# A change to a kernel

A Trainium2 kernel in raw Bass for eight cores. Each change is traced through the code before it is run; then its result is given, and at the end why.

## The inputs

From the reference program:

~~~python
D_MODEL = 1024
BATCH = 1
SEQ = 1024
DEPTH = 1
CHUNK = 64
N_META = 16
N_HEADS = 8
HEAD_DIM = 64
V_HEAD_DIM = 2 * HEAD_DIM
QK_COLS = N_HEADS * 2 * HEAD_DIM
ATTN_WIDTH = N_HEADS * V_HEAD_DIM
ROPE_DIMS = HEAD_DIM // 4
ROPE_THETA = 500000.0
Q_BLOCK = 128
NEG_INF = -1e30
CONV_WIDTH = D_MODEL
CONV_K = 31
SPLIT_IDX = [QK_COLS, 2 * QK_COLS, 2 * QK_COLS + ATTN_WIDTH,
             2 * QK_COLS + ATTN_WIDTH + 2 * CONV_WIDTH]
IN_COLS = 2 * QK_COLS + ATTN_WIDTH + 2 * CONV_WIDTH + 2 * D_MODEL
PEER_HEADS = 8
PEER_KEYS = 128
PEER_N = PEER_KEYS * PEER_KEYS
PEER_DKEY = 256
PEER_TOPK = 16
PEER_TOKEN_BLOCK = 128
LN_EPS = 1e-5
DEEPNORM_ALPHA = (2 * DEPTH) ** 0.25
DEEPNORM_BETA = (8 * DEPTH) ** -0.25
kernel_name = "hybrid_diffattn_conformer_peer_block"
~~~

The reference program's inputs, by name, type and shape, before any split over the cores:

~~~text
x: float32 [1, 1024, 1024]
meta: float32 [16, 1024]
ln_in_g: float32 [1024]
ln_in_b: float32 [1024]
w_in: float32 [1, 1024, 7168]
b_in: float32 [1, 7168]
lambda_q1: float32 [1, 64]
lambda_k1: float32 [1, 64]
lambda_q2: float32 [1, 64]
lambda_k2: float32 [1, 64]
subln_g: float32 [1, 128]
w_attn_proj: float32 [1, 1024, 1024]
dw_kernel: float32 [1, 31, 1024]
dw_bias: float32 [1, 1024]
conv_ln_g: float32 [1, 1024]
conv_ln_b: float32 [1, 1024]
w_conv_proj: float32 [1, 1024, 1024]
b_conv_proj: float32 [1, 1024]
w_out: float32 [1, 1024, 1024]
b_out: float32 [1, 1024]
ln1_g: float32 [1, 1024]
ln1_b: float32 [1, 1024]
peer_wq: float32 [1, 1024, 2048]
peer_subkeys: float32 [1, 8, 2, 128, 128]
peer_u: float32 [1, 16384, 1024]
peer_v: float32 [1, 16384, 1024]
ln2_g: float32 [1, 1024]
ln2_b: float32 [1, 1024]
~~~

## The kernel

This version passes the check below. Parts that the changes do not touch are left out, as marked.

~~~python
import math
import concourse.bass as bass
from concourse import mybir
F32 = mybir.dt.float32
F32R = mybir.dt.float32r
U32 = mybir.dt.uint32
ACT = mybir.ActivationFunctionType
ALU = mybir.AluOpType
AX = mybir.AxisListType
CORES = 8
P = 128
D = 1024
KD = D // P
T = 1024
M = 16
L = T + M
CHUNK = 64
HEADS = 8
HD = 64
ROT = HD // 8
# ... lines 21 to 24 left out
HALF = 4
TILES = T // P + 1
TURNED = HD + 2 * ROT
# ... lines 28 to 36 left out
META = PAD + T
COLS = PAD + L
C_QKV = 0
C_GLU = C_QKV + 12
C_QKV2 = C_GLU + 16
C_FILL = C_QKV2 + 12
FILL_GROUPS = [("gate", 0), ("gate", 1), ("conv", 0), ("gate", 2), ("conv", 1), ("gate", 3)]
C_ATTN = C_FILL + 4 * len(FILL_GROUPS)
C_OUT = C_ATTN + 8
C_QUERY = C_OUT + 8
C_U = C_QUERY + 16
C_V = C_U + 128
CHUNKS = C_V + 128
UGROUPS = 32
SEARCH = 2
PICKS = 29
CANDS = 4 * K + (K - 4) * 4
BATCH = 4
BATCHES = P // BATCH
GATES = [32 + 13 * b // 5 for b in range(BATCHES)]
COEFS = 120
WHOLE = [C_ATTN + x for x in (0, 1, 4, 5)] + [C_OUT + x for x in (4, 5, 6, 7)] + list(range(C_U + SEARCH + 4, C_U + SEARCH + 29))
BATCHES = P // BATCH
RUNS = [0, C_FILL, C_ATTN, C_U, C_V]
SPOTS = [(0, 1, 2, 3, 10, 11, 12), (0, 1, 2, 3, 10, 11, 12, 13, 14, 15),
         (0, 1, 2, 3, 10, 11, 12, 13, 14, 15, 18, 19, 20, 21),
# ... lines 63 to 69 stand in the diff
        self.raw, self.hi, self.lo, self.landed, self.made = [], [], [], [], []
        self.raw_before, self.parts_before = [], []
        last, loads = dict(LENT), {}
        for i in range(CHUNKS):
            use = len([x for x in RUNS if x <= i]) - 1
            r = min(SPOTS[use], key=lambda x: last.get(x, -1))
            h = min(HIGHS[use], key=lambda x: last.get(x, -1))
            self.raw.append(r), self.hi.append(h), self.lo.append(r)
            self.made.append(len([x for x in range(i + 1) if x not in WHOLE]))
            self.raw_before.append(last.get(r))
            self.parts_before.append(last.get(h))
            last[r] = i
            if i not in WHOLE:
                last[h] = i
            loads[r] = loads.get(r, 0) + 1
            self.landed.append(16 * loads[r])
class Chain:
    def __init__(self, eng, sem):
        self.eng, self.sem, self.n = eng, sem, 0
    def mark(self, ins):
        ins.then_inc(self.sem, 1)
        self.n += 1
        return self.n
    def then(self, ins):
        self.eng.wait_ge(self.sem, self.mark(ins))
def row(ap, n=P):
    return ap.rearrange("(o d) -> o d", o=1).to_broadcast([n, ap.shape[0]])
def tile_cols(t):
    if t == TILES - 1:
        return META, M
    return OWN + t * P, P
def encoder_block(nc, A, out):
# ... lines 102 to 108 left out
    X = 512 + 64 * KB
# ... lines 110 to 112 left out
    VA = KT + HALF * L * 4
    hT = place("hT", [P, 2, KD, COLS], X, F32R)
    hT_hi, hT_lo = hT[:, 0, :, :], hT[:, 1, :, :]
    kT = place("kT", [P, HALF, L], KT)
# ... lines 117 to 124 left out
    kmask = place("kmask", [P, L], MK, F32R)
    PR = MK + L * 4
    prob = place("prob", [P, 2, L], PR)
# ... lines 128 to 131 left out
    WT = PR + 2 * L * 4
# ... lines 133 to 144 left out
    cos_cols = place("cos_cols", [P, TILES, TURNED], PR)
    sin_cols = place("sin_cols", [P, TILES, TURNED], PR + TILES * TURNED * 4)
    rope_c = place("rope_c", [P, L], slot_at[13])
    rope_s = place("rope_s", [P, L], slot_at[13] + L * 4)
    k_swap = [place("k_swap0", [P, L], PR), place("k_swap1", [P, L], WT)]
# ... lines 150 to 152 left out
    prod = [place("prod0", [P, 4, P], PR + 5 * KB), place("prod1", [P, 4, P], QT + 4 * KB),
            place("prod2", [P, 4, P], slot_at[13] + 2 * L * 4)]
    mask_raw = place("mask_raw", [P, L], QT + 2 * KB)
# ... lines 156 to 159 left out
    cd = [beside(f"cd{f}", KD + 4 + f) for f in range(2)]
    v_bias = [beside(f"v_bias{f}", KD + 6 + f) for f in range(2)]
# ... lines 162 to 168 left out
    ln1_g, ln1_b, out_bias = ([beside(f"{x}{f}", 2 * i + f) for f in range(2)]
                              for i, x in enumerate(("ln1_g", "ln1_b", "out_bias")))
# ... lines 171 to 223 left out
    metaT = small("metaT", [P, KD, 3 * M], F32R)
# ... lines 225 to 242 left out
    PS = nc.alloc_psum_tensor("ps", [P, 8, BANK], F32)
# ... lines 244 to 246 left out
    qkb_in, vb_in = sem("qkb_in"), sem("vb_in")
# ... lines 248 to 250 left out
    ln_tr, ln_hi, ln_lo = sem("ln_tr"), sem("ln_hi"), sem("ln_lo")
# ... lines 252 to 257 left out
    tab_cols, tab_tr, tab_made = sem("tab_cols"), sem("tab_tr"), sem("tab_made")
# ... lines 259 to 261 left out
    at_s, at_mx, at_ex, at_rr, at_mix = (sem("at_" + x) for x in ("s", "mx", "ex", "rr", "mix"))
    at_rest = sem("at_rest")
    at_tr, at_wt, at_o, at_oev = (sem("at_" + x) for x in ("tr", "wt", "o", "oev"))
    y_tr, y_ev, y_var, y_std, y_hat = (sem("y_" + x) for x in ("tr", "ev", "var", "std", "hat"))
    z_tr, z_s, z_hi, z_lo = (sem("z_" + x) for x in ("tr", "s", "hi", "lo"))
    tgb_in, cdb_in, ga_ev, ga_th = (sem(x) for x in ("tgb_in", "cdb_in", "ga_ev", "ga_th"))
# ... lines 268 to 272 left out
    ln1_in, r_var, r_std, h1_done = (sem(x) for x in ("ln1_in", "r_var", "r_std", "h1_done"))
# ... lines 274 to 287 left out
    def chunk_source(i):
# ... lines 289 to 297 left out
        return A["u"][i - C_U] if i < C_V else A["v"][i - C_V]
# ... lines 299 to 305 left out
    S = [five[:, 0:L], five[:, 5 * BANK - L:5 * BANK]]
    REST = L - 2 * BANK
    KEY_RUNS = [[(0, BANK), (BANK, BANK), (2 * BANK, REST)], [(REST, BANK), (REST + BANK, BANK), (0, REST)]]
    W_AT = [(5, j * P) for j in range(4)] + [(6, P + j * P) for j in range(3)] + [(5, 0), (5, P)]
    W_RUNS = [(0, 4), (4, 3), (7, 2)]
# ... lines 311 to 316 left out
    def half_tiles(bank, f, n=P):
        return PS[:, bank, :].rearrange("p (k c) -> p k c", k=4)[:, :, 0:n]
    LN_ROWS = [P] * 8 + [PAD + M]
    def ln_cols(j):
        if j < TILES - 1:
            return [(0, P, OWN + j * P)]
        return [(0, PAD, 0), (PAD, M, META)]
# ... lines 324 to 342 left out
    def qkv_done(eng, half, u):
# ... lines 344 to 346 left out
        elif u == TILES:
# ... lines 348 to 361 left out
    with nc.Block() as block:
        @block.sync
        def _(sp):
# ... lines 365 to 367 left out
            for i in range(CHUNKS):
# ... lines 369 to 371 left out
                if i == in_values:
                    sp.wait_ge(at_o, HEADS)
# ... lines 374 to 387 left out
        def _(pool):
            for dst, src in ((cos_t[:, :, :], A["rope_cos"]), (sin_t[:, :, :], A["rope_sin"])):
                pool.dma_start(dst, src).then_inc(rope_in, 16)
            for j in range(2, TILES):
# ... lines 392 to 394 left out
                else:
                    pool.dma_start(xin[0:PAD + M, j % 2, :], A["halo_meta"]).then_inc(x_in[j % 2], 16)
                if j == 2:
                    pool.dma_start(q_bias[:, :], row(A["qk_bias"][0, 0:BANK])).then_inc(qkb_in, 16)
            for dst, src in ((mask_raw[:, :], A["kmask"]), (qsel_raw[:, :], A["qsel"])):
                pool.dma_start(dst, src).then_inc(mask_in, 16)
            for dst, src in ((chan[:, :, :], A["chan"]), (taps[:, :, :], A["taps"]), (hmask[:, :], A["hmask"]),
                             (lamv[:, 0, :], row(A["lambda_q1"])), (lamv[:, 1, :], row(A["lambda_k1"])),
                             (lamv[:, 2, :], row(A["lambda_q2"])), (lamv[:, 3, :], row(A["lambda_k2"])),
                             (sub_g[:, 0:1], A["subln_col"]), (iota[:, :], A["iota"])):
                pool.dma_start(dst, src).then_inc(param_in, 16)
            for half in range(2):
                pool.dma_start(k_bias[:, half, :], A["qk_bias"][half, BANK:D].rearrange("(h p) -> p h", p=P),
                               allow_slow_non_contiguous=True).then_inc(kb_in, 16)
            def swap_pairs(half):
                pool.wait_ge(k_clear, half + 1)
                for h in range(HALF):
                    g = half * HALF + h
                    pool.wait_ge(k_ev, g + 1)
                    if h >= 2:
                        pool.wait_ge(k_rope, g - 1)
                    for at in (0, HD):
                        for a, b in ((at, at + ROT), (at + ROT, at)):
                            pool.dma_start(k_swap[h % 2][a:a + ROT, :], kT[b:b + ROT, h, :]).then_inc(swap_in[h % 2], 16)
            swap_pairs(0)
            pool.wait_ge(at_o, HALF)
            pool.dma_start(q_bias[:, :], row(A["qk_bias"][1, 0:BANK])).then_inc(qkb_in, 16)
            swap_pairs(1)
            pool.wait_ge(used, C_FILL)
            def bias_rows(dst, name, halves, count):
# ... lines 425 to 431 stand in the diff
            pool.dma_start(sub[:, :, :], A["subkeys"]).then_inc(sub_in, 16)
        @block.tensor
        def _(pe):
            def three(dst, w_hi, w_lo, x_hi, x_lo, first, last):
                nc.tensor.matmul(dst, w_hi, x_hi, start=first, stop=False)
                nc.tensor.matmul(dst, w_hi, x_lo, start=False, stop=False)
                return nc.tensor.matmul(dst, w_lo, x_hi, start=False, stop=last)
            def project(dst, x_hi, x_lo, first_chunk, quarters=range(4), halves=None):
                for q in quarters:
                    c = first_chunk + q
                    if halves is not None and q % 2 == 0:
                        pe.wait_ge(halves, q // 2 + 1)
                    pe.wait_ge(lo_made, ring.made[c])
                    for e in range(2):
                        k = 2 * q + e
                        w = slice(e * BANK, e * BANK + BANK)
                        ins = three(dst, x_hi[:, k, :], x_lo[:, k, :], hi(c)[:, w], lo(c)[:, w], k == 0, k == KD - 1)
                    ins.then_inc(used, 1)
            def whole(dst, xs, c, first, last):
                pe.wait_ge(raw_in[ring.raw[c]], ring.landed[c])
                for e in range(2):
                    ins = nc.tensor.matmul(dst, xs[e], raw(c)[:, e * BANK:e * BANK + BANK], start=first and e == 0,
                                           stop=last and e == 1)
                ins.then_inc(used, 1)
            def turn_half(src, f, banks, done, count):
# ... lines 457 to 460 left out
                ins.then_inc(count, 1)
            def turn(src, banks, count):
                for f in range(2):
# ... lines 464 to 466 left out
                    ins.then_inc(count, 1)
            def turn_ln(j):
# ... lines 469 to 471 left out
                if j:
                    pe.wait_ge(ln_lo, 2 * j)
# ... lines 474 to 488 left out
            def glu_piece(x):
# ... lines 490 to 493 left out
                elif x:
# ... lines 495 to 508 left out
            def branch_piece(x):
# ... lines 510 to 512 left out
                    pe.wait_ge(at_ex, 4 * HALF)
                elif g and q == 0:
                    pe.wait_ge(ga_ev, g)
                if conv and q == 0:
                    pe.wait_ge(z_lo, 2)
                project(PS[:, fill_bank(g), :], zT_hi if conv else own_hi, zT_lo if conv else own_lo, C_FILL + 4 * g,
                        [q])
            def stacked(bank, k, w_hi, w_lo):
                both, high_rows = metaT[:, k, :], metaT[:, k, 0:M]
                if k == KD - 1:
                    nc.tensor.matmul(PS[0:M, bank, :], high_rows, w_lo, start=False, stop=False)
                ins = nc.tensor.matmul(PS[0:3 * M, bank, :], both, w_hi, start=k == 0, stop=k == KD - 1)
                if k < KD - 1:
                    ins = nc.tensor.matmul(PS[0:M, bank, :], high_rows, w_lo, start=False, stop=False)
                return ins
            def qkv_unit(half, u):
                t = unit_tile(u)
                c0, n = tile_cols(t)
                bank = unit_bank(u)
                first = qkv_first(half) + (0 if u == 0 else 4)
                one = u in (0, TILES)
                if u == 4:
                    pe.wait_ge(q_ev, half + 1)
                elif u > 4:
                    pe.wait_ge(v_ev, half * TILES + u - 4)
# ... lines 538 to 543 stand in the diff
                        if t == TILES - 1:
                            ins = stacked(bank, k, hi(c)[:, w], lo(c)[:, w])
                            continue
                        ins = three(PS[0:n, bank, :], hT_hi[:, k, c0:c0 + n], hT_lo[:, k, c0:c0 + n],
                                    hi(c)[:, w], lo(c)[:, w], k == 0, k == KD - 1)
                    if one:
                        ins.then_inc(used, 1)
                if not one:
                    ins.then_inc(pj, 1)
            def turn_query_rows(half):
                pe.wait_ge(q_rope, half + 1)
                for h in range(HALF):
                    ins = nc.tensor.transpose(PS[:, 4, h * P:h * P + P], q_rows[:, h * P:h * P + P], identity[:, :])
                ins.then_inc(q_tr, 1)
            def turn_tables(u):
                pe.wait_ge(q_turned, 1)
                if u < 8:
                    i, cols = (0, cos_cols) if u == 4 else (1, sin_cols)
                    pe.wait_ge(tab_cols, i + 1)
                    pe.wait_ge(tab_made, i)
                    for t in range(TILES - 1):
                        ins = nc.tensor.transpose(PS[0:TURNED, 4 + t // 4, t % 4 * P:t % 4 * P + P], cols[:, t, :],
                                                  identity[:, :])
# ... lines 567 to 581 stand in the diff
                else:
                    pe.wait_ge(k_ev, half * HALF + h - 1)
                for q in range(4):
                    c = qkv_first(half) + 8 + q
                    if h == 0:
                        pe.wait_ge(lo_made, ring.made[c])
                    for e in range(2):
                        k = 2 * q + e
                        w = slice(e * BANK + h * P, e * BANK + h * P + P)
                        for x, (part, rows) in enumerate(((hi, hT_hi), (hi, hT_lo), (lo, hT_hi))):
                            for i, (c0, n) in enumerate(KEY_BLOCKS):
                                ins = nc.tensor.matmul(PS[:, key_bank(h) + i, 0:n], part(c)[:, w],
                                                       rows[:, k, OWN + c0:OWN + c0 + n],
                                                       start=k == 0 and x == 0, stop=k == KD - 1 and x == 2)
                    if h == HALF - 1:
                        ins.then_inc(used, 1)
                if h < HALF - 1:
                    ins.then_inc(kj, 1)
            def scores(half, h):
                g = half * HALF + h
                def run(m, i, at, last):
                    r = slice(m * HD, m * HD + HD)
                    c, n = KEY_RUNS[m][i]
                    if at == 0:
                        nc.tensor.matmul(S[m][:, c:c + n], qT[r, h, :], kT[r, h, c:c + n], start=True, stop=False)
# ... lines 607 to 622 left out
            def turn_weights(half, h, runs):
                g = half * HALF + h
                if runs[0] == 0:
                    pe.wait_ge(at_mix, g + 1)
                    pe.wait_ge(at_wt, 3 * g)
                    pe.wait_ge(at_oev, g)
                for b in runs:
                    j0, count = W_RUNS[b]
                    if b == 2:
                        pe.wait_ge(at_wt, 3 * g + 1)
                    for j in range(j0, j0 + count):
                        n = P if j < TILES - 1 else M
                        bank, at = W_AT[j]
                        ins = nc.tensor.transpose(PS[0:n, bank, at:at + P], prob[:, 1, j * P:j * P + n],
                                                  identity[:, :])
                    ins.then_inc(at_tr, 1)
            def sum_values(half, h):
                g = half * HALF + h
                for j in range(TILES):
                    if j == 0:
                        pe.wait_ge(at_wt, 3 * g + 2)
                    elif j == W_RUNS[2][0]:
                        pe.wait_ge(at_wt, 3 * g + 3)
                    n = P if j < TILES - 1 else M
                    ins = nc.tensor.matmul(PS[:, 6, 0:P], wT[0:n, j, :], v_sb[0:n, j, h * P:h * P + P],
                                           start=(j == 0), stop=(j == TILES - 1))
                ins.then_inc(at_o, 1)
# ... lines 650 to 656 stand in the diff
                for u in range(TILES + 1):
                    if half == 0 and 1 <= u <= TILES:
                        if u < TILES:
                            turn_ln(u)
                        pe.wait_ge(ln_lo, 2 * u)
                    qkv_unit(half, u)
                    if half == 0 and u in (4, 6, 8):
                        turn_tables(u)
                    if u == 1:
                        turn_query_rows(half)
                for h in range(HALF):
                    key_unit(half, h)
                pe.wait_ge(v_ev, (half + 1) * TILES)
                pe.wait_ge(k_ev, half * HALF + 3)
                if half == 0:
                    pe.wait_ge(mask_made, 2)
                scores(half, 0)
                pe.wait_ge(k_ev, half * HALF + 4)
                if half:
                    pe.wait_ge(conv_done, 2 * (TAPS - 1))
                    turn(y_conv[:, :, :].rearrange("p k t -> p (k t)"), (5, 6), y_tr)
                fill = branch_piece if half else glu_piece
                ahead = AHEAD[half]
                for x in range(ahead):
                    fill(x)
                for h in range(HALF):
# ... lines 683 to 687 left out
                    elif h == 0:
                        pe.wait_ge(y_ev, 2)
                    elif h == 1:
# ... lines 691 to 712 left out
            def early(dst, x_hi, x_lo, first_chunk, first, last):
                for e in range(2):
                    c = first_chunk + e
                    pe.wait_ge(lo_made, ring.made[c])
                    for y in range(2):
                        k, w = 2 * e + y, slice(y * BANK, y * BANK + BANK)
                        ins = three(dst, x_hi[:, k, :], x_lo[:, k, :], hi(c)[:, w], lo(c)[:, w], first and k == 0,
                                    last and k == 3)
                    ins.then_inc(used, 1)
            def late(dst, x, first_chunk, first, last):
                for e in range(2):
                    whole(dst, [x[:, 2 * e + y, :] for y in range(2)], first_chunk + e, first and e == 0, last and e == 1)
# ... lines 725 to 785 left out
            for i in range(C_V - C_U):
# ... lines 787 to 796 left out
                elif i == 1:
                    score_query(3)
                elif i == PICKS:
# ... lines 800 to 804 left out
                elif i >= COEFS and i - COEFS in (0, 2):
# ... lines 806 to 808 left out
            def second(i, f):
                b, j = divmod(i, 4)
                c = C_V + i
# ... lines 812 to 828 left out
        def _(act):
# ... lines 830 to 833 left out
            def high(upto):
                nonlocal made
                for i in range(made, min(upto, CHUNKS)):
                    if i in WHOLE:
                        continue
                    act.wait_ge(raw_in[ring.raw[i]], ring.landed[i])
                    if ring.parts_before[i] is not None:
                        act.wait_ge(used, ring.parts_before[i] + 1)
                    nc.scalar.activation(hi(i), raw(i), ACT.Copy).then_inc(hi_made, 1)
                made = max(made, min(upto, CHUNKS))
            c = Chain(act, act_chain)
            def ln_moments(j):
# ... lines 846 to 850 left out
                nc.scalar.activation(mv[0:n, u, 0:1], total, ACT.Copy, scale=1.0 / D)
                c.then(nc.scalar.activation(shift, total, ACT.Copy, scale=-1.0 / D))
# ... lines 853 to 859 left out
            def high_ln(j):
                for f in range(2):
                    act.wait_ge(ln_tr, 2 * j + f + 1)
                    for r0, n, c0 in ln_cols(j):
                        rows = half_tiles(ln_bank(f), f)[:, :, r0:r0 + n]
                        if meta_part(j, c0):
                            nc.scalar.activation(metaT[:, 4 * f:4 * f + 4, 0:M], rows, ACT.Copy)
                        ins = nc.scalar.activation(hT_hi[:, 4 * f:4 * f + 4, c0:c0 + n], rows, ACT.Copy)
                    ins.then_inc(ln_hi, 1)
            def high_turned(dst, banks, turned, count, scale=1.0, halves=range(2)):
                for f in halves:
                    act.wait_ge(turned, f + 1)
                    nc.scalar.activation(dst[:, 4 * f:4 * f + 4, :], half_tiles(banks[f], f), ACT.Copy,
                                         scale=scale).then_inc(count, 1)
# ... lines 874 to 876 left out
                                     scale=0.5).then_inc(glu_ev, 1)
            taken = 0
            def tap_products(upto):
                nonlocal taken
                for x in range(taken, min(upto, 2 * TAPS)):
                    if fused(x):
                        continue
                    k, q = divmod(x, 2)
                    if k and tap_products_made.index(x) >= len(prod):
                        act.wait_ge(conv_done, tap_products_made[tap_products_made.index(x) - len(prod)] - 1)
                    for y in range(4):
                        j = 4 * q + y
                        src = u_pad[:, j, k:k + P]
                        if k == 0:
                            ins = nc.scalar.activation(y_conv[:, j, :], src, ACT.Identity, bias=chan[:, 2, j:j + 1],
                                                       scale=taps[:, j, 0:1])
                        else:
                            ins = nc.scalar.activation(prod_of(x)[:, y, :], src, ACT.Copy, scale=taps[:, j, k:k + 1])
                    ins.then_inc(tap_done, 1)
                taken = max(taken, min(upto, 2 * TAPS))
            root(0)
            act.wait_ge(x_used, 1)
            nc.scalar.activation(ln_g[:, :], spread(0), ACT.Copy).then_inc(rows_copied, 1)
            high(1)
            act.wait_ge(ln_xn, 1)
# ... lines 902 to 909 stand in the diff
                act.wait_ge(q_tr, half + 1)
                nc.scalar.activation(qT[:, :, :], half_tiles(4, 0), ACT.Copy, scale=HD ** -0.5).then_inc(q_turned, 1)
            def table_cols(i, tab, cols, sign):
                act.wait_ge(rope_in, 32)
                act.wait_ge(eps_set, 2)
                for at in (0, HD):
                    nc.scalar.activation(cols[:, :, at:at + ROT], tab[:, :, :], ACT.Copy, scale=sign)
                    ins = nc.scalar.activation(cols[:, :, at + ROT:at + 2 * ROT], tab[:, :, :], ACT.Copy)
                ins.then_inc(tab_cols, 1)
            def table_copy(step):
                act.wait_ge(tab_tr, step + 1)
                if step < 2:
# ... lines 922 to 929 stand in the diff
                if half == 0 and h == 0:
                    act.wait_ge(kb_in, 32)
                b, n = key_bank(h), KEY_BLOCKS[1][1]
                bias = k_bias[:, half, h:h + 1]
                nc.scalar.activation(kT[:, h, 0:L - 2 * n], PS[:, b, 0:L - 2 * n], ACT.Identity, bias=bias)
                nc.scalar.activation(kT[:, h, L - 2 * n:L].rearrange("p (b c) -> p b c", b=2), PS[:, b + 1:b + 3, 0:n],
                                     ACT.Identity, bias=bias).then_inc(k_ev, 1)
            def v_copy(half, u):
                t = unit_tile(u)
                _, n = tile_cols(t)
                qkv_done(act, half, u)
                nc.scalar.activation(v_sb[0:n, t, :], PS[0:n, unit_bank(u), :],
# ... lines 942 to 949 stand in the diff
                else:
                    act.wait_ge(at_tr, 3 * g)
                nc.scalar.activation(prob[:, m, :], S[m], ACT.Exp, bias=negmax[:, m:m + 1],
                                     accum_out=sums[:, g % 2, m:m + 1]).then_inc(at_ex, 1)
            def weights_copy(g, runs):
                for b in runs:
                    j0, count = W_RUNS[b]
                    act.wait_ge(at_tr, 3 * g + b + 1)
                    bank, at = W_AT[j0]
                    full = count if b < 2 else count - 1
                    ins = nc.scalar.activation(wT[:, j0:j0 + full, :].rearrange("p j t -> p (j t)"),
                                               PS[:, bank, at:at + full * P], ACT.Copy)
                    if b == 2:
                        bank, at = W_AT[TILES - 1]
                        ins = nc.scalar.activation(wT[0:M, TILES - 1, :], PS[0:M, bank, at:at + P], ACT.Copy)
                    ins.then_inc(at_wt, 1)
            def gate_out(x):
                kind, g = FILL_GROUPS[x]
                if kind == "gate":
                    act.wait_ge(ga_ev, x + 1)
                    nc.scalar.activation(tg[g][:, :], tg[g][:, :], ACT.Tanh, scale=0.5).then_inc(ga_th, 1)
            def squares(f):
                act.wait_ge(o_biased, f + 1)
                nc.scalar.activation(o_sq[:, 1, :, :], o_all[:, f * HALF:f * HALF + HALF, :], ACT.Square,
                                     scale=2.0 ** -70).then_inc(o_small, 1)
            for half in range(2):
                first = qkv_first(half)
                fill = C_FILL if half else C_GLU
                if half:
                    act.wait_ge(u_masked, 1)
                high(first + 6)
                for u in range(TILES + 1):
# ... lines 982 to 985 left out
                    if u == 0:
                        high(first + 10)
                    if u == TILES:
                        high(first + 12)
# ... lines 990 to 995 left out
                    elif u == 2:
                        table_cols(0, cos_t, cos_cols, 1.0)
                    elif u == 3:
                        table_cols(1, sin_t, sin_cols, -1.0)
                    elif u in (5, 7, 9):
                        table_copy((u - 5) // 2)
                for h in range(HALF):
                    if h == 0:
                        v_copy(half, TILES)
                    if h == 1:
                        high(fill + 2)
                    if half:
                        tap_products(taps_until(TILES + 1 + h))
                    elif h == 1:
                        act.wait_ge(mask_in, 32)
                        nc.scalar.activation(kmask[:, :], mask_raw[:, :], ACT.Copy).then_inc(mask_made, 1)
                        nc.scalar.activation(qsel[:, :], qsel_raw[:, :], ACT.Copy).then_inc(mask_made, 1)
                    elif h == 2:
# ... lines 1014 to 1016 left out
                    if h == HALF - 1:
                        high(fill + 4)
                    key_copy(half, h)
                high(fill + 5)
                if half:
                    for f in range(2):
                        act.wait_ge(y_tr, f + 1)
                        nc.scalar.activation(y_tok[:, f * BANK:f * BANK + BANK], PS[:, 5 + f, :],
                                             ACT.Copy).then_inc(y_ev, 1)
# ... lines 1026 to 1030 left out
                for h in range(HALF):
# ... lines 1032 to 1034 left out
                    high(fill + 4 * h + AHEAD[half] + 6)
                    act.wait_ge(at_o, g)
# ... lines 1037 to 1044 left out
                    high(fill + 4 * h + AHEAD[half] + 8)
                    if half == 0:
                        glu_out(2 * h + 1)
                    elif h == 1:
# ... lines 1049 to 1051 left out
                    act.wait_ge(at_o, g + 1)
                    nc.scalar.activation(o_all[:, g, :], PS[:, 6, 0:P], ACT.Copy, scale=rr[:, g % 2, 0:1]).then_inc(at_oev, 1)
                    if half == 1 and h == 0:
# ... lines 1055 to 1060 left out
                        act.wait_ge(used, C_FILL)
                        for f in range(2):
                            act.wait_ge(z_s, f + 1)
                            nc.scalar.activation(zT_hi[:, 4 * f:4 * f + 4, :], z[:, 4 * f:4 * f + 4, :],
                                                 ACT.Copy).then_inc(z_hi, 1)
            high(C_FILL + 22)
            squares(1)
            high(C_ATTN)
            act.wait_ge(o_var, 1)
            nc.scalar.activation(o_ms[:, 1, :], o_ms[:, 1, :], ACT.Sqrt).then_inc(o_std, 1)
            high(C_ATTN + 2)
            high(C_ATTN + 3)
            high_turned(oT_hi, (6, 7), o_tr, o_hi, sub_g[:, 1:2], [0])
            act.wait_ge(o_tr, 2)
            nc.scalar.activation(oT_late[:, :, :], half_tiles(7, 1), ACT.Copy, scale=sub_g[:, 1:2]).then_inc(o_late, 1)
            high(C_ATTN + 4)
            gate_out(len(FILL_GROUPS) - 1)
            high(C_OUT + 1)
            high_turned(mT_hi, (2, 3), m_tr, m_hi, 0.5, [0])
            high(C_OUT + 4)
            act.wait_ge(m_tr, 2)
            nc.scalar.activation(mT_late[:, :, :], half_tiles(3, 1), ACT.Copy, scale=0.5).then_inc(m_late, 1)
            high(C_QUERY + 2)
# ... lines 1084 to 1086 left out
            def query_copy(g):
# ... lines 1088 to 1090 left out
                nc.scalar.activation(q_tok[:, g % 2, :], PS[:, g % 2, :], ACT.Copy).then_inc(qy_ev, 1)
            def turned_copy(g):
# ... lines 1093 to 1095 left out
                nc.scalar.activation(qyT[:, g % 2, :, :], half_tiles(2 + g % 2, 0), ACT.Copy).then_inc(qy_tev, 1)
            def score_copy(g):
                act.wait_ge(qy_s, g + 1)
                nc.scalar.activation(s[:, 4 * g:4 * g + 4, :], half_tiles(4 + g % 2, 0), ACT.Copy).then_inc(qy_sev, 1)
            for g in range(4):
                high(C_QUERY + 4 * g + 8)
                if g == 0:
                    act.wait_ge(h_lo, 2)
                    nc.scalar.activation(h1T[:, :, :], PS[:, 6:8, :].rearrange("p f (k t) -> p (f k) t", t=P),
                                         ACT.Copy).then_inc(h_all, 1)
# ... lines 1106 to 1110 left out
            def scale_hots(b):
                act.wait_ge(hot_bare, batch_count(b))
                for x in range(BATCH):
                    y = BATCH * b + x
                    ins = nc.scalar.activation(hot2[:, b % 2, x, :], hot2[:, b % 2, x, :], ACT.Copy,
                                               scale=picks[:, 2, y:y + 1])
                ins.then_inc(hot_act, 1)
            def gate_copy(b):
                act.wait_ge(g_mm, b + 1)
                t = BATCH * b
                nc.scalar.activation(gate_tab[:, :, t:t + BATCH], PS[:, b % 2, :].rearrange("p (t a) -> p a t", t=BATCH),
                                     ACT.Copy).then_inc(g_ev, 1)
            def high_coef(b):
                act.wait_ge(cf_done, b + 1)
                if b >= 2:
                    act.wait_ge(used, C_V + 4 * (b - 1))
                nc.scalar.activation(c_hi[:, b % 2, :, :], gate_tab[:, 4 * b:4 * b + 4, :], ACT.Copy).then_inc(ch, 1)
            for i in range(C_V - C_U):
                n, q = divmod(i, 4)
                high(C_U + i + 5)
# ... lines 1131 to 1137 left out
                elif i == 1:
                    score_copy(3)
                elif i == SEARCH + 20:
                    act.wait_ge(cv_found, 1)
                    nc.scalar.activation(pick[:, 2, :, :], pick[:, 2, :, :], ACT.Exp).then_inc(cv_exp, 1)
                elif i == PICKS:
                    act.wait_ge(p_tr, 1)
                    nc.scalar.activation(picks[:, :, :].rearrange("p j t -> p (j t)"), PS[:, 2, 0:3 * P],
                                         ACT.Copy).then_inc(p_ev, 1)
                elif i in (COEFS + 2, COEFS + 5):
# ... lines 1148 to 1152 left out
            for i in range(KEYS):
                high(C_V + i + 5)
# ... lines 1155 to 1159 left out
        def _(dve):
            c = Chain(dve, chain)
            made = 0
            def low(upto):
                nonlocal made
                for i in range(made, min(upto, CHUNKS)):
                    if i in WHOLE:
                        continue
                    dve.wait_ge(hi_made, ring.made[i])
                    nc.vector.tensor_tensor(lo(i), raw(i), hi(i).bitcast(F32),
                                            ALU.subtract).then_inc(lo_made, 1)
                made = max(made, min(upto, CHUNKS))
            def moments(x, n, u, count):
                nc.vector.bn_stats(stats[0:n, 0, :], x[0:n, 0:BANK])
                c.then(nc.vector.bn_stats(stats[0:n, 1, :], x[0:n, BANK:D]))
                variance(n, u, count)
            def variance(n, u, count):
                c.then(nc.vector.bn_aggr(mv[0:n, u, :], stats[0:n, :, :].rearrange("p a b -> p (a b)")))
                nc.vector.tensor_scalar(std[0:n, u, 0:1], mv[0:n, u, 1:2], LN_EPS, None, ALU.add).then_inc(count, 1)
            def norm(j):
                n, u = LN_ROWS[j], j % 2
                dst = h_own[:, :] if j == 0 else xn[0:n, u, :]
# ... lines 1182 to 1190 left out
                nc.vector.scalar_tensor_tensor(dst, xin[0:n, u, :], mv[0:n, u, 0:1],
# ... lines 1192 to 1198 left out
                nc.vector.scalar_tensor_tensor(dst, dst, std[0:n, u, 1:2], spread(1) if j == 0 else ln_b[0:n, :], ALU.mult,
                                               ALU.add).then_inc(ln_xn, 1)
            def low_ln(j):
                for f in range(2):
                    dve.wait_ge(ln_hi, 2 * j + f + 1)
                    for r0, n, c0 in ln_cols(j):
                        ks = slice(4 * f, 4 * f + 4)
                        src, dst = hT_hi[:, ks, c0:c0 + n], hT_lo[:, ks, c0:c0 + n]
                        rows = half_tiles(ln_bank(f), f)[:, :, r0:r0 + n]
                        if meta_part(j, c0):
                            nc.vector.tensor_tensor(metaT[:, ks, 2 * M:3 * M], rows, metaT[:, ks, 0:M].bitcast(F32),
                                                    ALU.subtract)
                        ins = nc.vector.tensor_tensor(dst, rows, src.bitcast(F32), ALU.subtract)
                    ins.then_inc(ln_lo, 1)
            def low_turned(dst, high_part, banks, high_made, count, scale, halves=range(2)):
                for f in halves:
                    k = slice(4 * f, 4 * f + 4)
                    dve.wait_ge(high_made, f + 1)
                    nc.vector.scalar_tensor_tensor(dst[:, k, :], half_tiles(banks[f], f), scale,
                                                   high_part[:, k, :].bitcast(F32), ALU.mult,
                                                   ALU.subtract).then_inc(count, 1)
            def glu_add(x):
# ... lines 1221 to 1224 left out
                dst = (glu_a if value else glu_t)[:, j % 2, :]
# ... lines 1226 to 1230 left out
                nc.vector.scalar_tensor_tensor(dst, glu_parts[:, 0, :], chan[:, 1 - value, j:j + 1],
# ... lines 1232 to 1237 left out
            taken = 2
            def add_taps(upto):
                nonlocal taken
                for x in range(taken, min(upto, 2 * TAPS)):
                    k, q = divmod(x, 2)
                    if k >= 2:
                        dve.wait_ge(conv_done, 2 * (k - 2) + q + 1)
                    if fused(x):
                        for j in range(4 * q, 4 * q + 4):
                            ins = nc.vector.scalar_tensor_tensor(y_conv[:, j, :], u_pad[:, j, k:k + P],
                                                                 taps[:, j, k:k + 1], y_conv[:, j, :], ALU.mult,
                                                                 ALU.add)
                    else:
                        dve.wait_ge(tap_done, len([z for z in range(x + 1) if not fused(z)]))
                        y = y_conv[:, 4 * q:4 * q + 4, :]
                        ins = nc.vector.tensor_tensor(y, y, prod_of(x)[:, :, :], ALU.add)
                    ins.then_inc(conv_done, 1)
                taken = max(taken, min(upto, 2 * TAPS))
            nc.vector.memset(ones[:, :], 1.0).then_inc(ones_set, 1)
            nc.vector.memset(eps[:, :], LN_EPS).then_inc(eps_set, 1)
            nc.vector.memset(metaT[:, :, M:2 * M].bitcast(F32), 0.0)
            nc.vector.memset(cos_cols[:, :, :], 1.0)
            nc.vector.memset(sin_cols[:, :, :], 0.0).then_inc(eps_set, 1)
            norm(0)
# ... lines 1262 to 1269 stand in the diff
                nc.vector.tensor_tensor(x, PS[:, 0, :], q_bias[:, :], ALU.add).then_inc(q_ev, 1)
                dve.wait_ge(q_ev, half + 1)
                xm = x.rearrange("p (x d) -> p x d", d=HD)
                r1, r2 = xm[:, :, 0:ROT], xm[:, :, ROT:2 * ROT]
                cs, sn = (y[:, 0, :].unsqueeze(1).to_broadcast([P, 8, ROT]) for y in (cos_t, sin_t))
                for j, (a, b) in enumerate(((r1, cs), (r2, sn), (r2, cs), (r1, sn))):
                    ins = nc.vector.tensor_tensor(rot[:, j, :, :], a, b, ALU.mult)
                c.then(ins)
                nc.vector.tensor_tensor(r1, rot[:, 0, :, :], rot[:, 1, :, :], ALU.subtract)
                nc.vector.tensor_tensor(r2, rot[:, 2, :, :], rot[:, 3, :, :], ALU.add).then_inc(q_rope, 1)
            def clear_swaps(half):
                dve.wait_ge(q_turned, half + 1)
                if half == 0:
                    dve.wait_ge(tab_tr, 3)
                else:
                    dve.wait_ge(at_o, HALF)
                nc.vector.memset(k_swap[0][0:TURNED, :], 0.0)
                nc.vector.memset(k_swap[1][0:TURNED, :], 0.0).then_inc(k_clear, 1)
            def rotate_swapped(half, h):
                dve.wait_ge(swap_in[h % 2], 64 * (2 * half + h // 2 + 1))
                x = k_swap[h % 2][0:TURNED, :]
                return c.mark(nc.vector.tensor_tensor(x, x, rope_s[0:TURNED, :], ALU.mult))
            def rotate_keys(half, h):
                keys = kT[0:TURNED, h, :]
                return c.mark(nc.vector.tensor_tensor(keys, keys, rope_c[0:TURNED, :], ALU.mult))
            def rotate_sum(half, h, made):
                keys = kT[0:TURNED, h, :]
                dve.wait_ge(chain, made)
                nc.vector.tensor_tensor(keys, keys, k_swap[h % 2][0:TURNED, :], ALU.add).then_inc(k_rope, 1)
# ... lines 1299 to 1301 left out
            def maxima(half, h):
                g = half * HALF + h
                dve.wait_ge(at_s, 2 * g + 2)
                for m in range(2):
                    nc.vector.tensor_reduce(negmax[:, m:m + 1], S[m], AX.X, ALU.max, negate=True).then_inc(at_mx, 1)
# ... lines 1307 to 1317 left out
            def branch_add(x):
                kind, g = FILL_GROUPS[x]
                dst = tg[g] if kind == "gate" else cd[g]
                dve.wait_ge(tgb_in, 64)
                dve.wait_ge(cdb_in, 32)
                dve.wait_ge(used, C_FILL + 4 * x + 4)
                nc.vector.tensor_tensor(dst[:, :], PS[:, fill_bank(x), :], dst[:, :], ALU.add).then_inc(ga_ev, 1)
            def mean_squares(f):
                hs = slice(f * HALF, f * HALF + HALF)
                dve.wait_ge(vb_in, 32)
                dve.wait_ge(at_oev, f * HALF + HALF)
                o2 = o_all[:, hs, :].rearrange("p h e -> p (h e)")
                nc.vector.scalar_tensor_tensor(o2, v_bias[f][:, :], lam[:, 4:5], o2, ALU.mult,
# ... lines 1331 to 1337 left out
            for half in range(2):
                first = qkv_first(half)
                fill = C_FILL if half else C_GLU
# ... lines 1341 to 1346 left out
                low(first + 6)
                low(first + 8)
                dve.wait_ge(qkb_in, 16 * (half + 1))
                dve.wait_ge(rope_in, 32)
                for u in range(TILES + 1):
# ... lines 1352 to 1357 left out
                    if u == 1:
                        low(first + 10)
                    if u == TILES:
                        low(first + 12)
                    if half:
                        add_taps(taps_until(u))
                for h in range(HALF):
                    if h == 0:
                        clear_swaps(half)
                        if half == 0:
                            dve.wait_ge(tab_made, 3)
                        dve.wait_ge(v_meta, half + 1)
                        v_rest = v_sb[0:M, TILES - 1, :]
                        nc.vector.tensor_tensor(v_rest, PS[2 * M:3 * M, unit_bank(TILES), :], v_rest,
# ... lines 1372 to 1376 left out
                    if h == 1:
                        low(fill + 2)
                    if half:
                        add_taps(taps_until(TILES + 1 + h))
                    elif h == 1:
# ... lines 1382 to 1386 left out
                    elif h == 3:
# ... lines 1388 to 1392 left out
                low(fill + 5)
# ... lines 1394 to 1410 left out
                for h in range(HALF):
# ... lines 1412 to 1414 left out
                    low(fill + 4 * h + AHEAD[half] + 4)
                    if h + 1 < HALF and half + h:
                        maxima(half, h + 1)
                    if half == 0:
                        if h:
                            glu_add(4 * h + 2)
                        low(fill + 4 * h + 7)
                        glu_add(4 * h + 3)
                        glu_mix(2 * h)
                    else:
                        branch_add(h)
                        low(fill + 4 * h + AHEAD[half] + 6)
# ... lines 1427 to 1434 left out
                    if half == 1 and h == 2:
                        dve.wait_ge(ln1_in, 96)
                        for f in range(2):
                            w = slice(f * BANK, f * BANK + BANK)
                            nc.vector.scalar_tensor_tensor(h_own[:, w], h_own[:, w], ALPHA, out_bias[f][:, :], ALU.mult,
                                                           ALU.add).then_inc(halved, 1)
                    if h + 1 < HALF:
                        mix(half, h + 1)
                        if half == 0:
                            glu_add(4 * h + 4)
                            low(fill + 4 * h + 8)
# ... lines 1446 to 1448 left out
            low(C_FILL + 22)
            mean_squares(1)
            low(C_FILL + 23)
# ... lines 1452 to 1461 left out
            low(C_ATTN)
# ... lines 1463 to 1472 left out
            low(C_ATTN + 3)
            low_turned(oT_lo, oT_hi, (6, 7), o_hi, o_lo, sub_g[:, 1:2], [0])
            low(C_ATTN + 7)
            dve.wait_ge(ga_th, 4)
            for f in range(2):
                ins = nc.vector.scalar_tensor_tensor(cd[f][:, :], tg[2 + f][:, :], 1.0, cd[f][:, :], ALU.add, ALU.mult)
            c.then(ins)
            for f in range(2):
                w = slice(f * BANK, f * BANK + BANK)
                low(C_OUT + 2 if f else C_ATTN + 8)
                dve.wait_ge(used, C_ATTN + 4 * f + 4)
                c.then(nc.vector.scalar_tensor_tensor(merged[:, w], tg[f][:, :], 1.0, PS[:, f, :], ALU.add, ALU.mult))
                nc.vector.tensor_tensor(merged[:, w], merged[:, w], cd[f][:, :], ALU.add).then_inc(m_done, 1)
                if f:
                    low(C_OUT + 4)
                else:
                    low(C_OUT + 1)
                    low_turned(mT_lo, mT_hi, (2, 3), m_hi, m_lo, 0.5, [0])
            dve.wait_ge(halved, 3)
            for f in range(2):
                w = slice(f * BANK, f * BANK + BANK)
                low(C_QUERY + f + 1)
# ... lines 1495 to 1509 left out
            low(C_QUERY + 20)
# ... lines 1511 to 1528 left out
            def search(x):
                if x < 2:
                    best_eight(sv, s, range(8 * x, 8 * x + 8))
                elif x < 6:
                    index_and_drop(sv, si, s, s_left, range(4 * (x - 2), 4 * (x - 2) + 4))
                elif x < 8:
                    next_eight(sv, s_left, range(8 * (x - 6), 8 * (x - 6) + 8))
                elif x < 10:
                    index_next(sv, si, s_left, range(8 * (x - 8), 8 * (x - 8) + 8))
                elif x == 10:
# ... lines 1539 to 1546 left out
                elif x < 13:
                    best_eight(cv, cand, range(4 * (x - 11), 4 * (x - 11) + 4))
                elif x < 17:
                    index_and_drop(cv, ci, cand, cand_left, range(2 * (x - 13), 2 * (x - 13) + 2))
                elif x < 19:
                    next_eight(cv, cand_left, range(4 * (x - 17), 4 * (x - 17) + 4))
                elif x < 21:
                    index_next(cv, ci, cand_left, range(4 * (x - 19), 4 * (x - 19) + 4))
                elif x == 21:
# ... lines 1556 to 1567 left out
                elif x < 28:
                    j, y = divmod(x - 22, 3)
                    for k0, n in ((0, K // 2), (K // 2, K)):
# ... lines 1571 to 1576 left out
                        elif y == 1:
# ... lines 1578 to 1582 left out
                elif x == 28:
# ... lines 1584 to 1613 left out
            for i in range(C_V - C_U):
                low(C_U + i + 5)
# ... lines 1616 to 1619 left out
                elif i == SEARCH + 23:
# ... lines 1621 to 1629 left out
                elif i == COEFS + 4:
                    coef(1)
                elif i in (COEFS + 3, COEFS + 6):
                    low_coef((i - COEFS) // 6)
            for i in range(KEYS):
                b = i // 4 + 1
                low(C_V + i + 5)
# ... lines 1637 to 1659 left out
def _layout(inputs):
# ... lines 1661 to 1670 left out
    def col(v):
        return v.reshape(-1, P).T
# ... lines 1673 to 1676 left out
    for half in range(2):
# ... lines 1678 to 1686 left out
    common = {
        "weights": np.concatenate(parts),
        "u": moving(f("peer_u").T), "v": f("peer_v").reshape(KEYS, P, D),
# ... lines 1690 to 1694 left out
        "v_bias": b[2 * D:q3], "gate_bias": b[q3 + 2 * D:],
# ... lines 1696 to 1701 left out
    for name in ("ln_in_g", "ln_in_b", "lambda_q1", "lambda_k1", "lambda_q2", "lambda_k2", "b_conv_proj", "b_out",
# ... lines 1703 to 1707 left out
    positions = np.arange(L, dtype=np.float32)
# ... lines 1709 to 1711 left out
    for core in range(CORES):
        order = [core] + [x for x in range(CORES) if x != core]
        flat = frames.reshape(T, D)
        before = flat[core * P - PAD:core * P] if core else np.concatenate([meta[:PAD - M], meta])
        where = np.concatenate([M + x * P + np.arange(P) for x in order]
                               + [np.arange(M), np.zeros(P - M, np.int64)])
        kmask = np.zeros((P, L), np.float32)
# ... lines 1719 to 1725 left out
        if core == 0:
            hmask[:, 0:PAD - M] = 0.0
# ... lines 1728 to 1730 left out
def kernel(**inputs):
# ... lines 1732 to 1742 left out
    return np.concatenate([r.results[c]["out"] for c in range(CORES)]).reshape(1, T, D)
~~~

## The check

Each version is built for the chip and then run in the instruction-level simulator with its race detector on. The run must end, and the outputs must be finite and agree with the reference within bounds. A version can fail by a data race, a semaphore race, a deadlock, NaN or inf, wrong values, a read of memory that it has not written, or a refusal by the build. The simulator fills memory that was never written with NaN and refuses most reads of bytes that still belong to an earlier tile.

## Change 1, to the kernel above

~~~diff
--- before.py
+++ after.py
@@ -63,7 +63,7 @@
          (0, 1, 2, 3, 10, 11, 12, 13, 14), (0, 1, 2, 3, 10, 11, 12, 13, 14, 16, 17)]
 HIGHS = [(4, 5, 6, 7, 8, 9)] * 3 + [(4, 5, 6, 7, 8)] * 2
 ROPE_SLOTS = (13, 14, 15)
-LENT = {13: C_FILL - 1, 14: C_FILL - 1, 15: C_FILL - 1, 16: C_V - 1, 17: C_V - 1, 18: C_FILL + 16, 19: C_FILL + 16, 20: C_FILL + 16, 21: C_FILL + 16}
+LENT = {13: C_FILL + 1, 14: C_FILL + 1, 15: C_FILL + 1, 16: C_V - 1, 17: C_V - 1, 18: C_FILL + 16, 19: C_FILL + 16, 20: C_FILL + 16, 21: C_FILL + 16}
 SLOTS = 22
 class Ring:
     def __init__(self):
@@ -425,7 +425,9 @@
                 for g, half_row in zip(halves, dst):
                     pool.dma_start(half_row[:, :], row(A[name][g * BANK:g * BANK + BANK])).then_inc(count, 16)
             bias_rows(tg, "gate_bias", range(4), tgb_in)
-            for dst, name, count in ((cd, "b_conv_proj", cdb_in), (v_bias, "v_bias", vb_in), (out_bias, "b_out", ln1_in),
+            bias_rows(cd, "b_conv_proj", range(2), cdb_in)
+            pool.wait_ge(at_o, HALF + 1)
+            for dst, name, count in ((v_bias, "v_bias", vb_in), (out_bias, "b_out", ln1_in),
                                      (ln1_g, "ln1_g", ln1_in), (ln1_b, "ln1_b", ln1_in)):
                 bias_rows(dst, name, range(2), count)
             pool.wait_ge(used, C_OUT + 6)
@@ -538,6 +540,8 @@
                 for q in range(4):
                     c = first + q
                     pe.wait_ge(lo_made, ring.made[c])
+                    if half == 0 and u == 0 and q == 2:
+                        pe.wait_ge(ln_lo, 2)
                     for e in range(2):
                         k = 2 * q + e
                         w = slice(e * BANK, e * BANK + BANK)
@@ -567,15 +571,16 @@
                 else:
                     pe.wait_ge(tab_made, 2)
                     for i, cols in enumerate((cos_cols, sin_cols)):
-                        ins = nc.tensor.transpose(PS[0:TURNED, 4, i * M:i * M + M], cols[0:M, TILES - 1, :],
+                        ins = nc.tensor.transpose(PS[0:TURNED, 5, i * M:i * M + M], cols[0:M, TILES - 1, :],
                                                   identity[0:M, 0:M])
                 ins.then_inc(tab_tr, 1)
             def key_unit(half, h):
                 if h == 0:
                     pe.wait_ge(v_ev, half * TILES + 7)
                     pe.wait_ge(q_turned, half + 1)
+                    pe.wait_ge(tab_made, 2)
+                elif h == 1:
                     pe.wait_ge(tab_made, 3)
-                elif h == 1:
                     if half:
                         pe.wait_ge(at_oev, HALF)
                         pe.wait_ge(glu_copied, 2 * KD)
@@ -650,7 +655,7 @@
             turn_ln(0)
             for half in range(2):
                 if half == 0:
-                    pe.wait_ge(ln_lo, 2)
+                    pe.wait_ge(ln_lo, 1)
                 else:
                     pe.wait_ge(at_ex, 2 * HALF)
                     pe.wait_ge(at_wt, 3 * HALF)
@@ -902,8 +907,8 @@
             nc.scalar.activation(ln_b[:, :], spread(1), ACT.Copy).then_inc(rows_copied, 1)
             high_ln(0)
             high(2)
+            high(4)
             root(1)
-            high(4)
             act.wait_ge(eps_set, 1)
             ln_moments(2)
             def query_rows_copy(half):
@@ -922,8 +927,8 @@
                     ins = nc.scalar.activation((rope_c, rope_s)[step][0:TURNED, 0:T],
                                                PS[0:TURNED, 4:6, :].rearrange("p b c -> p (b c)"), ACT.Copy)
                 else:
-                    nc.scalar.activation(rope_c[0:TURNED, T:L], PS[0:TURNED, 4, 0:M], ACT.Copy)
-                    ins = nc.scalar.activation(rope_s[0:TURNED, T:L], PS[0:TURNED, 4, M:2 * M], ACT.Copy)
+                    nc.scalar.activation(rope_c[0:TURNED, T:L], PS[0:TURNED, 5, 0:M], ACT.Copy)
+                    ins = nc.scalar.activation(rope_s[0:TURNED, T:L], PS[0:TURNED, 5, M:2 * M], ACT.Copy)
                 ins.then_inc(tab_made, 1)
             def key_copy(half, h):
                 key_done(act, half, h)
@@ -942,8 +947,8 @@
                                      ACT.Copy).then_inc(v_meta if t == TILES - 1 else v_ev, 1)
             def exp_map(half, h, m):
                 g = half * HALF + h
+                act.wait_ge(at_mx, 2 * g + m + 1)
                 if m == 0:
-                    act.wait_ge(at_mx, 2 * g + 2)
                     act.wait_ge(at_mix, g)
                     if g >= 2:
                         act.wait_ge(at_rr, g - 1)
@@ -1262,8 +1267,8 @@
             low(1)
             low_ln(0)
             low(2)
+            low(4)
             norm(1)
-            low(4)
             def query_rows(half):
                 qkv_done(dve, half, 0)
                 x = q_rows[:, :]
~~~

### Trace

1. Hunks in order.
- `LENT[13..15]` goes from `C_FILL - 1` to `C_FILL + 1`: ring slots and load waits.
- Pool: `cd` biases first, then `wait_ge(at_o, HALF + 1)`, then `v_bias`, `out_bias`, `ln1_g`, `ln1_b`.
- `qkv_unit`: extra `ln_lo >= 2` at half 0, u 0, q 2.
- `turn_tables` third step: bank 4 becomes bank 5. `key_unit`: `tab_made` 2 at h 0, 3 at h 1.
- PE prologue: `ln_lo` 2 becomes 1.
- ACT: `high(4)` before `root(1)`. `table_copy` reads bank 5.
- `exp_map`: `at_mx` wait becomes `2 * g + m + 1`, for both maps.
- DVE: `low(4)` before `norm(1)`.

2. Ring. C_QKV = 0, C_GLU = 12, C_QKV2 = 28, C_FILL = 40, so the lent value goes from 39 to 41. At i = 40 the seven ordinary slots hold lasts 33..39, so chunks 40..46 take those and chunk 47 takes the slot last used by 40. At i = 48 the minimum is 41, tied among an ordinary slot and 13, 14, 15; the lower index wins, so 13 is first taken by chunk 49 with `raw_before` 41, which means `used` 42. The earlier assignment let chunk 47 into slot 13 at `used` 40. The new release is later, so `rope_c`, `rope_s` and `prod2` are held longer.

3. Could that starve ACT? Chunk 47 now needs `used` 41 to load. Its high part has six slots, so `parts_before` is 41 and `high` already needs `used` 42. Chunk 48 loads at 42, high part at 43. The high-part wait dominates, so no cycle is added there. The last chunk of slots 11 to 15 shifts near C_U; what else occupies slots 15 and 18..21 afterwards is in left-out lines.

4. Pool wait. `at_o` reaches 5 at `sum_values(1, 0)`. Consumers are `vb_in` 32 in `mean_squares` and `ln1_in` 96 on DVE at half 1, h 2. Does either block `sum_values(1, 0)`? The h 2 wait comes after the h 0 work on DVE, and `mix(half, h + 1)` at the end of each trip implies `mix(1, 0)` precedes the loop. The call of `mean_squares(0)` is in left-out lines, so that edge cannot be fully closed; nothing printed forms a cycle. `tgb_in` 64 and `cdb_in` 32, needed by `branch_add(0)`, still come before the new wait.

5. `ln_lo` 1. `low_ln(0)` increments once per f, and f 0 covers k 0..3. PE at q 0, 1 reads k 0..3; q 2 reads k 4, after the new `ln_lo >= 2`. Matching high parts are covered because DVE waited `ln_hi` first. Does unit 0 share a bank with the rows DVE still reads for f 1? The query result is `PS[:, 0, :]`, and `q_ev` is first waited for at u 4, with `v_ev` at `u - 4` after, which points to banks 0..3 for units. The printed waits suggest layer-norm tiles lie above them, although `ln_bank` itself is left out. `turn_ln(1)` still waits for `ln_lo` 2.

6. Reordering of `high(4)`/`root(1)` and `low(4)`/`norm(1)`. `high(4)` needs raw chunks 2 and 3 and no `used`, since six high slots are fresh. DVE's `low(4)` needs `hi_made` 4, which ACT gives before it enters `root(1)`. Both queues moved together; no crossed wait appears.

7. Bank 5 for the table remainder. Step 2 waits `tab_made` 2, so ACT has finished both earlier reads of banks 4 and 5. ACT's copy reads the same bank 5, columns 0..15 and 16..31. Does `key_unit(half, 0)` write bank 5 before that copy? It waits `v_ev` 7 and `q_turned` (bank 4), while h 1 waits `at_oev` (bank 6, per `PS[:, 6, 0:P]`). Three banks per head, as `key_copy` shows, fits {2,3,4} and {5,6,7}. Under that reading h 0 needs only 2 and h 1 has 3. `key_bank` is left out, but the waits agree. DVE still waits `tab_made` 3 before rotating.

8. `exp_map`. Before, map 0 waited for `at_mx >= 2 * g + 2`, both maxima. Now at g 0 it waits for 1, and map 1 for 2. Data: `negmax[:, 0]` is written by the first reduce, so the bias is ready; `sums` and `prob[:, 0]` keep their waits.

9. Which banks do the maps use? `S = [five[:, 0:L], five[:, 5 * BANK - L:5 * BANK]]`, L = 1040, BANK = 512. S[0] is columns 0..1039: banks 0, 1 and the first 16 columns of the third. S[1] is columns 1520..2559: the last 16 of the third, then the fourth and fifth. `KEY_RUNS[1]`, with run `(0, REST)` and REST = 16, confirms the boundary. The maps share the third bank, on all 128 partitions.

10. Trip g 0: DVE issues the reduce of S[0], `at_mx` 1, then the reduce of S[1], `at_mx` 2. ACT is released at 1 and reads S[0] with `ACT.Exp` while DVE reads S[1]. No line orders these two instructions. `at_mix >= g` is 0, and at later g refers to the previous head. The same holds at g 4 and g 7. The Trainium skill (PSUM) says two engines on one bank and quadrant collide even when both read and their columns are disjoint; the bank must be guarded, not the address.

11. Could it be harmless because both only read, or because DVE touches the shared bank at its start and ACT at its end? That separation is timing, not a wait. The kernel elsewhere orders ACT behind DVE where both only read: `h1T` is copied after `h_lo` 2, although its data needs only the turned tiles in banks 6 and 7. The removed `2 * g + 2` had the same effect. A detector that ignores read-read pairs would let it through; that is the doubt.

12. Ranking. The ring, `ln_lo`, table and reorder edits hold on the printed lines. The unordered pair in step 10 exists on every head and is first met at head 0 of half 0: ACT's exponent of S[0] against DVE's maximum of S[1] in one PSUM bank. The forecast is a bank conflict reported as a data race, with some chance that read-read is tolerated.

Verdict before the run: it fails with a data race (chance of passing: 30 in 100).

### Result

The version failed with a data race.

~~~text
PsumBankConflict: PSUM bank conflict (core 0): Activation READ(ps) and the earlier DVE READ(ps) both use PSUM bank 2, partitions 0-31, and nothing orders them: the earlier instruction is DVE instruction #108 and engine Activation is only synchronized with DVE instructions through #107.
Prior Instruction I-7818 : DVE TensorReduce out=[dt.float32@negmax_199_set+1:[[2, 128], [1, 1]]] in=[dt.float32@ps_set+1520:[[4096, 128], [1, 1040]]] op=AluOpType.max axis=AxisListType.X negate=True  update:S[at_mx]++1
Current Instruction I-5908 : ACT Activation wait:S[at_mix]>=0 out=[dt.float32@prob_57_set:[[2080, 128], [1, 1040]], dt.float32@sums_200_set:[[4, 128], [1, 1]]] in=[dt.float32@ps_set:[[4096, 128], [1, 1040]], dt.float32@negmax_199_set:[[2, 128], [1, 1]], 1, 0] func=ActivationFunctionType.Exp  update:S[at_ex]++1
~~~

## Trying a fix

Steps 9 and 10 of the trace found this fault. The message's PSUM bank 2 is the third bank, shared by S[0] and S[1]: DVE instruction #108 is the reduce from ps+1520, 1040 columns, and the Activation is map 0's `ACT.Exp` from ps+0, ordered only through #107, the reduce of S[0]. Map 0 must again wait for both maxima.

~~~diff
--- before.py
+++ after.py
@@ -948,6 +948,6 @@
             def exp_map(half, h, m):
                 g = half * HALF + h
-                act.wait_ge(at_mx, 2 * g + m + 1)
                 if m == 0:
+                    act.wait_ge(at_mx, 2 * g + 2)
                     act.wait_ge(at_mix, g)
                     if g >= 2:
~~~

With `at_mx` at `2 * g + 2`, both reduces of head g are complete before map 0 reads bank 2, and map 1 follows on the same queue, so every head is closed. DVE issues both reduces back to back, so no cycle arises. The remaining risk is a second fault hidden behind this one: the new `LENT` values, the `ln_lo` wait of 1, the later Pool loads, or bank 5 against the left-out `key_bank`. Chance of passing: 82 in 100.

The patched version passed the check.

The patch cures the fault: map 0 again waits for both reduces, and the run confirms it in the simulator (the patched version was not run on a chip). It gives up the overlap of map 0's exponent with the reduce of `S[1]`. "map 1 follows on the same queue" guesses at left-out calls of `exp_map`. The other hunks passed together; none was tested alone, so none is proven singly.

## Why change 1 failed

The Trainium skill (PSUM) gives the rule: ScalarE and VectorE accesses to one bank and quadrant have to be ordered, even where both read and the columns are disjoint. Before the change, `act.wait_ge(at_mx, 2 * g + 2)` gave that order. A chip would meet this fault if the reads of the shared third bank overlap in time: the skill reports ScalarE-read against VectorE-read on one bank and quadrant raising the collision error on 20 of 20 executes, mostly with wrong data.

The trace in hindsight. The forecast was right. Steps 8 to 10 decided it: the lowered `at_mx` count and the shared third bank.

Step 12 overstates: "The ring, `ln_lo`, table and reorder edits hold on the printed lines". Step 4 itself could not close its edge, and steps 3, 5 and 7 leaned on left-out slot use, `ln_bank` and `key_bank`. Step 11's `h1T` comparison is a guess, since the lines that raise `h_lo` are left out.

The result settles step 11's doubt: the checker reports a pair of reads. The patched version keeps all the other edits, so the check accepts them together. Steps 10 and 12 give the unordered pair to every head; the message names only the pair at head 0, and the lines that call `exp_map` are left out, so the later heads are not shown.

To carry over. When a wait that covers several reads of PSUM is split into one wait per piece, work out the banks of each piece: where two pieces share a bank and a 32-partition quadrant, a ScalarE access to one and a VectorE access to the other must still be ordered, even if both only read.
